# Per-head schedule of the GLA attention phase: norm, state, gate and value steps reordered, sample queries copied out, small decay tiles repacked

A Trainium2 kernel in Tile, reviewed for correctness before it was run.

## The reference

~~~python
import jax, jax.numpy as jnp
from jax import lax
import numpy as np
D_MODEL = 2048
BATCH = 1
SEQ = 512
DEPTH = 2
DEC_BATCH = 1
DEC_SEQ = 64
PAST_LEN = 128
CHUNK = 64
N_MIXERS = 2
N_GLA_LAYERS = (DEPTH + 1) // 2
N_CONV_LAYERS = DEPTH // 2
GLA_HEADS = 4
GLA_DK = D_MODEL // 2
GLA_DV = D_MODEL
GLA_DK_HEAD = GLA_DK // GLA_HEADS
GLA_DV_HEAD = GLA_DV // GLA_HEADS
GATE_RANK = 16
GATE_NORM = 16.0
GLA_IN = 2 * GLA_DK + 2 * GLA_DV + GATE_RANK
CONV_DIM = D_MODEL
CONV_WIDTH = 31
CONV_PAD = CONV_WIDTH - 1
CONV_IN = 3 * CONV_DIM
EPS = 1e-6
kernel_name = 'hybrid_gla_conformer_stream_step'
def _rmsnorm(x, g):
    x32 = x.astype(jnp.float32)
    y = x32 * lax.rsqrt(jnp.mean(x32 * x32, axis=-1, keepdims=True) + EPS)
    return (y * g.astype(jnp.float32)).astype(x.dtype)
def _layernorm(x, g, b):
    x32 = x.astype(jnp.float32)
    mu = jnp.mean(x32, axis=-1, keepdims=True)
    xc = x32 - mu
    y = xc * lax.rsqrt(jnp.mean(xc * xc, axis=-1, keepdims=True) + EPS)
    return (y * g.astype(jnp.float32) + b.astype(jnp.float32)).astype(x.dtype)
def _gla_recurrence(q, k, v, loga, s0):
    B, L, H, _ = q.shape
    dv = v.shape[-1]
    c = CHUNK if L >= CHUNK else L
    n = L // c
    def to_chunks(t):
        return t.reshape(B, n, c, H, t.shape[-1]).transpose(1, 0, 3, 2, 4)
    mask = jnp.tril(jnp.ones((c, c), dtype=bool))
    def step(S, inp):
        qc, kc, vc, ac = inp
        b = jnp.cumsum(ac, axis=-2)
        b_last = b[:, :, -1:, :]
        qe = qc * jnp.exp(b)
        ke = kc * jnp.exp(-b)
        att = jnp.where(mask, jnp.einsum('bhtd,bhsd->bhts', qe, ke), 0.0)
        o = jnp.einsum('bhts,bhsv->bhtv', att, vc) + jnp.einsum('bhtd,bhdv->bhtv', qe, S)
        kd = kc * jnp.exp(b_last - b)
        S = jnp.exp(b_last[:, :, 0, :])[..., None] * S + jnp.einsum('bhsd,bhsv->bhdv', kd, vc)
        return S, o
    S, o = lax.scan(step, s0, (to_chunks(q), to_chunks(k), to_chunks(v), to_chunks(loga)))
    o = o.transpose(1, 0, 3, 2, 4).reshape(B, L, H, dv)
    return o, S
def _gla_mixer(h, w_in, w_a2, b_a, g_norm, w_out, s0):
    B, L, _ = h.shape
    proj = h @ w_in
    q, k, v, r, a1 = jnp.split(
        proj, [GLA_DK, 2 * GLA_DK, 2 * GLA_DK + GLA_DV, 2 * GLA_DK + 2 * GLA_DV], axis=-1)
    loga = jax.nn.log_sigmoid((a1 @ w_a2 + b_a).astype(jnp.float32)) / GATE_NORM
    f32 = jnp.float32
    qh = q.astype(f32).reshape(B, L, GLA_HEADS, GLA_DK_HEAD) * (GLA_DK_HEAD ** -0.5)
    kh = k.astype(f32).reshape(B, L, GLA_HEADS, GLA_DK_HEAD)
    vh = v.astype(f32).reshape(B, L, GLA_HEADS, GLA_DV_HEAD)
    ah = loga.reshape(B, L, GLA_HEADS, GLA_DK_HEAD)
    o, s = _gla_recurrence(qh, kh, vh, ah, s0.astype(f32))
    o = o * lax.rsqrt(jnp.mean(o * o, axis=-1, keepdims=True) + EPS)
    o = o.reshape(B, L, GLA_DV) * g_norm.astype(f32)
    y = (o.astype(h.dtype) * jax.nn.silu(r)) @ w_out
    return y, s.astype(s0.dtype)
def _conv_mixer(h, w_in, b_in, conv_w, conv_b, ln_g, ln_b, w_out, buf):
    proj = h @ w_in + b_in
    a, ga, z = jnp.split(proj, [CONV_DIM, 2 * CONV_DIM], axis=-1)
    u = a * jax.nn.sigmoid(ga)
    u_ext = jnp.concatenate([buf.astype(u.dtype), u], axis=1)
    c = lax.conv_general_dilated(
        u_ext, conv_w[:, None, :], window_strides=(1,), padding='VALID',
        dimension_numbers=('NWC', 'WIO', 'NWC'), feature_group_count=CONV_DIM) + conv_b
    c = _layernorm(c, ln_g, ln_b)
    y = (jax.nn.silu(c) * jax.nn.silu(z)) @ w_out
    return y, u_ext[:, -CONV_PAD:, :]
def _trunk(x, gla_states, conv_bufs, norm_g, final_norm_g, gla_w_in, gla_w_a2, gla_b_a,
           gla_norm_g, gla_w_out, conv_w_in, conv_b_in, conv_w, conv_b, conv_ln_g,
           conv_ln_b, conv_w_out):
    new_gla, new_conv = [], []
    for i in range(DEPTH):
        h = _rmsnorm(x, norm_g[i])
        j = i // N_MIXERS
        if i % N_MIXERS == 0:
            y, s = _gla_mixer(h, gla_w_in[j], gla_w_a2[j], gla_b_a[j], gla_norm_g[j],
                              gla_w_out[j], gla_states[j])
            new_gla.append(s)
        else:
            y, s = _conv_mixer(h, conv_w_in[j], conv_b_in[j], conv_w[j], conv_b[j],
                               conv_ln_g[j], conv_ln_b[j], conv_w_out[j], conv_bufs[j])
            new_conv.append(s)
        x = x + y
    return _rmsnorm(x, final_norm_g), jnp.stack(new_gla), jnp.stack(new_conv)
def setup_inputs(seed: int = 0) -> dict:
    key = jax.random.key(seed)
    ks = jax.random.split(key, 20)
    n = jax.random.normal
    f = jnp.float32
    return {
        'x_prompt': n(ks[0], (BATCH, SEQ, D_MODEL), f),
        'x_sample': n(ks[1], (DEC_BATCH, DEC_SEQ, D_MODEL), f),
        'state_gla': 0.5 * n(ks[2], (N_GLA_LAYERS, DEC_BATCH, GLA_HEADS, GLA_DK_HEAD, GLA_DV_HEAD), f),
        'state_conv': 0.5 * n(ks[3], (N_CONV_LAYERS, DEC_BATCH, CONV_PAD, CONV_DIM), f),
        'norm_g': 1.0 + 0.02 * n(ks[4], (DEPTH, D_MODEL), f),
        'final_norm_g': 1.0 + 0.02 * n(ks[5], (D_MODEL,), f),
        'gla_w_in': n(ks[6], (N_GLA_LAYERS, D_MODEL, GLA_IN), f) * D_MODEL ** -0.5,
        'gla_w_a2': n(ks[7], (N_GLA_LAYERS, GATE_RANK, GLA_DK), f) * GATE_RANK ** -0.5,
        'gla_b_a': 0.1 * n(ks[8], (N_GLA_LAYERS, GLA_DK), f),
        'gla_norm_g': 1.0 + 0.02 * n(ks[9], (N_GLA_LAYERS, GLA_DV), f),
        'gla_w_out': n(ks[10], (N_GLA_LAYERS, GLA_DV, D_MODEL), f) * GLA_DV ** -0.5,
        'conv_w_in': n(ks[11], (N_CONV_LAYERS, D_MODEL, CONV_IN), f) * D_MODEL ** -0.5,
        'conv_b_in': 0.02 * n(ks[12], (N_CONV_LAYERS, CONV_IN), f),
        'conv_w': n(ks[13], (N_CONV_LAYERS, CONV_WIDTH, CONV_DIM), f) * CONV_WIDTH ** -0.5,
        'conv_b': 0.02 * n(ks[14], (N_CONV_LAYERS, CONV_DIM), f),
        'conv_ln_g': 1.0 + 0.02 * n(ks[15], (N_CONV_LAYERS, CONV_DIM), f),
        'conv_ln_b': 0.02 * n(ks[16], (N_CONV_LAYERS, CONV_DIM), f),
        'conv_w_out': n(ks[17], (N_CONV_LAYERS, CONV_DIM, D_MODEL), f) * CONV_DIM ** -0.5,
    }
def reference(x_prompt, x_sample, state_gla, state_conv, norm_g, final_norm_g, gla_w_in,
              gla_w_a2, gla_b_a, gla_norm_g, gla_w_out, conv_w_in, conv_b_in, conv_w, conv_b,
              conv_ln_g, conv_ln_b, conv_w_out):
    gla0 = jnp.zeros((N_GLA_LAYERS, x_prompt.shape[0], GLA_HEADS, GLA_DK_HEAD, GLA_DV_HEAD),
                     state_gla.dtype)
    conv0 = jnp.zeros((N_CONV_LAYERS, x_prompt.shape[0], CONV_PAD, CONV_DIM), state_conv.dtype)
    y_prompt, gla_p, conv_p = _trunk(
        x_prompt, gla0, conv0, norm_g, final_norm_g, gla_w_in, gla_w_a2, gla_b_a, gla_norm_g,
        gla_w_out, conv_w_in, conv_b_in, conv_w, conv_b, conv_ln_g, conv_ln_b, conv_w_out)
    y_sample, gla_s, conv_s = _trunk(
        x_sample, state_gla, state_conv, norm_g, final_norm_g, gla_w_in, gla_w_a2, gla_b_a,
        gla_norm_g, gla_w_out, conv_w_in, conv_b_in, conv_w, conv_b, conv_ln_g, conv_ln_b,
        conv_w_out)
    return (y_prompt, y_sample, gla_p, conv_p, gla_s, conv_s)
_drawn_inputs = setup_inputs
def setup_inputs(seed=0):
    import zlib
    import numpy as np
    out = dict(_drawn_inputs(seed))
    spreads = {}
    factors = {'final_norm_g': 2.74,
     'gla_norm_g': 5.071,
     'conv_b': 4.683,
     'conv_ln_g': 7.686,
     'conv_ln_b': 8.0}
    for name, (base, spread) in spreads.items():
        noise = np.random.default_rng([zlib.crc32(name.encode()), seed]).standard_normal(out[name].shape)
        drawn = base * np.exp(spread * noise) if base else spread * noise
        out[name] = __import__('jax').numpy.asarray(drawn.astype(out[name].dtype))
    for name, factor in factors.items():
        out[name] = (out[name] * factor).astype(out[name].dtype)
    return out
~~~

## The kernel before

This version passed the check below.

Parts that the change does not touch are left out, as marked.

~~~python
from contextlib import nullcontext
import numpy as np
import concourse.bacc as _bacc
import concourse.bass as bass
import concourse.mybir as mybir
from concourse.bass_utils import run_bass_kernel_spmd
from concourse.masks import make_identity
from concourse.tile import TileContext
F32 = mybir.dt.float32
F32R = mybir.dt.float32r
AF = mybir.ActivationFunctionType
ALU = mybir.AluOpType
PSUM = bass.MemoryType.PSUM
P = 128
D = 2048
KT = 16
TP = 512
TS = 64
T = TP + TS
HT = T // 2
H = 4
DKH = 256
DVH = 512
RANK = 16
EPS = 1e-6
PRIO = 400
WARM = 9
SQ_EARLY = 4
SIDE = 7
ZB = 8
Z_AFTER = (7,)
GN = 16.0
W = 31
PAD = 30
UX = PAD + TP + PAD + TS
CW = UX - PAD
S_OFF = PAD + TP + PAD
PC_G0, PC_G1, PC_GF, PC_BA, PC_GN = 0, 16, 32, 48, 56
PC_BIN, PC_CB, PC_LG, PC_LB, PC_CW = 72, 120, 136, 152, 168
PC_A = PC_CW
PC_ST = PC_CW + 16 * W
PC_N = PC_ST + 16 * PAD
def emit(nc, tc, x, wg, wa1, wa2, wgo, wc, wco, par, s0, y, sp_out, ss_out, cv_out):
# ... lines 44 to 55 left out
    def pool(name, bufs=1, **kw):
        cm = tc.tile_pool(name=name, bufs=bufs, **kw)
# ... lines 58 to 67 left out
    def psum_pool(key, name, bufs):
        psum[key] = tc.tile_pool(name=name, bufs=bufs, space=PSUM)
# ... lines 70 to 77 left out
    pr = cp.tile([P, PC_N], F32, name="pr")
    ident = cp.tile([P, P], F32, name="ident")
    onesr = cp.tile([P, P], F32R, name="onesr")
    ones = onesr.bitcast(F32)
    eps = cp.tile([P, 1], F32, name="eps")
# ... lines 83 to 85 left out
    def tmp(name, w=T, dt=F32):
        return s2.tile([P, w], dt, tag="s2", name=name)
# ... lines 88 to 92 left out
    def load_raw(src, half, name, p=None, tag="raw"):
        raw = (p or wraw).tile([P, 8, P], F32, tag=tag, name=name)
        state["dma"] = nc.sync.dma_start(raw, src[:, half * 8 : half * 8 + 8, :])
        return raw
    def to_unit(i, raw, w=8, src=None):
        hi = whl.tile([P, 8, P], F32R, tag="whi", name=f"whi{i}")
        lo = whl.tile([P, 8, P], F32R, tag="wlo", name=f"wlo{i}")
# ... lines 100 to 107 left out
    def plain_chunk(i, src, half):
# ... lines 109 to 111 left out
        raw = wraw.tile([P, 8, P], F32, tag="raw", name=f"raw{i}")
        hi = whl.tile([P, 8, P], F32R, tag="whi", name=f"whi{i}")
        lo = whl.tile([P, 8, P], F32R, tag="wlo", name=f"wlo{i}")
# ... lines 115 to 121 left out
    def plan_pair(w1, w2):
# ... lines 123 to 129 left out
        def u1(i):
            r1 = d["r1"]
            d["r2"] = r2 = load_raw(w2, 0, f"rawx{i}", wx["p"], "rawx")
            t2 = wx["p"].tile([P, 4, P], F32, tag="t2", name=f"t2_{i}")
# ... lines 134 to 175 left out
    def mm_k(ps, hi, lo, kk, k):
        st, sp = k == 0, k == KT - 1
        for j in range(2):
            nc.tensor.matmul(ps[j], hi[:, kk, :], ah[k][:, j * HT : (j + 1) * HT],
                             start=st, stop=False)
        for j in range(2):
            nc.tensor.matmul(ps[j], hi[:, kk, :], al[k][:, j * HT : (j + 1) * HT],
                             start=False, stop=False)
        for j in range(2):
            nc.tensor.matmul(ps[j], lo[:, kk, :], ah[k][:, j * HT : (j + 1) * HT],
                             start=False, stop=sp)
    def mm_chunk(ps, ci, half):
# ... lines 188 to 190 left out
    def new_slot(k, name):
        a = slot.tile([P, T], F32R, tag=f"ah{k}", name=f"{name}h{k}")
        b = slot.tile([P, T], F32R, tag=f"al{k}", name=f"{name}l{k}")
        return a, b
    LEAD = 4
    rot = {"n": 0}
    def bank(name):
        return psb.tile([P, 512], F32, tag="bank", name=name)[:, :HT]
    def main_tile(name):
        rot["n"] += 1
        if pool_s[0] is not None and rot["n"] % 3 == 0:
            return [pool_s[0].tile([P, 512], F32, tag="main", bufs=2, name=f"{name}_{j}")[:, :HT] for j in range(2)]
# ... lines 203 to 220 left out
    def make_ops(src1, src2, name, engs, plain=False):
        tags = {"A11": 0, "S2": 2, "S3": 4, "S1": 6}
        ops.clear()
        def put(n, h, src):
            t = []
            for part in "hl":
                if n in tags:
                    t.append(slot.tile([P, T], F32R, tag=f"a{part}{tags[n] + h}", name=f"{name}{n}{part}{h}"))
                else:
                    tag = "S4" if n == "A21" else n
                    t.append(wx[tag].tile([P, T], F32R, tag=f"{tag}{part}{h}", name=f"{name}{n}{part}{h}"))
# ... lines 232 to 254 left out
    def prod(dst, n, unit, o, start, stop):
        hi, lo = unit
        for k in range(4):
            a, b = (x[:, k % 2, :] for x in ops[n][k // 2])
            for i, (w, v) in enumerate(((hi, a), (hi, b), (lo, a))):
                nc.tensor.matmul(dst, w[:, o + k, :], v, start=start and k == 0 and i == 0,
                                 stop=stop and k == 3 and i == 2, skip_group_check=True)
    def plain8(dst, unit, start, stop, js=(0, 1)):
        hi, lo = unit
        for k in range(8):
            for i, (w, v) in enumerate(((hi, ah[8 + k]), (hi, al[8 + k]), (lo, ah[8 + k]))):
                for j in js:
                    nc.tensor.matmul(dst[j], w[:, k, :], v[:, j * HT : (j + 1) * HT],
                                     start=start[j] and k == 0 and i == 0, stop=stop[j] and k == 7 and i == 2,
                                     skip_group_check=True)
    def run_pair(c, f1, f2, addend, evac):
        c11, c21, c12 = (bank(f"c{n}_{f1}") for n in ("11", "21", "12"))
        pb = pool_s[0].tile([P, 512], F32, tag="main", bufs=2, name=f"cb_{f1}")[:, :HT]
# ... lines 273 to 308 left out
    def prod8(dst, n, unit, first):
        hi, lo = unit
        for k in range(8):
            a, b = operand(n, k)
            for i, (w, v) in enumerate(((hi, a), (hi, b), (lo, a))):
                nc.tensor.matmul(dst, w[:, k, :], v, start=first and k == 0 and i == 0,
                                 stop=k == 7 and i == 2, skip_group_check=True)
    def run_full(c, f1, f2, func, done, middle=None):
        c11, c12, c21 = (bank(f"d{n}_{f1}") for n in ("11", "12", "21"))
        pb = pool_s[0].tile([P, 512], F32, tag="main", bufs=2, name=f"db_{f1}")[:, :HT]
# ... lines 319 to 347 left out
    def run_plain(c, f1, f2, addend, evac):
# ... lines 349 to 351 left out
        for n in range(2):
            hi, lo = ready.pop(c + n)
            for k in range(8):
                for i, (w, p) in enumerate(((hi, 0), (hi, 1), (lo, 0))):
                    for j in range(2):
                        a = ops[f"A{j + 1}{k // 4 + 1}"][k % 4 // 2][p][:, k % 2, :]
                        nc.tensor.matmul(pst[n][j], w[:, k, :], a, start=k == 0 and i == 0, stop=False,
                                         skip_group_check=True)
            ensure(c + 5 + n)
# ... lines 361 to 364 left out
    def col_sums(dst, sqs, c0, c1):
# ... lines 366 to 371 left out
        for i, (w, sq) in enumerate(mms):
            nc.tensor.matmul(dst, w, sq[:, c0:c1], start=(i == 0), stop=(i == len(mms) - 1))
    def parts(src, name):
        hi, lo = tmp(f"{name}h", dt=F32R), tmp(f"{name}l", dt=F32R)
# ... lines 376 to 378 left out
    def rstd_from(sqs, n, name, c0=0, c1=T):
        w = c1 - c0
        v = tmp(f"v_{name}", w)
        yv = stat.tile([P, w], F32, tag="rs", name=f"rs_{name}", bufs=2)
        t = tmp(f"t_{name}", w)
        mt = pool_a[0].tile([P, 2, 512], F32, tag="acc", name=f"m_{name}") if pool_s[0] is None else None
        for j in range(w // HT):
            if mt is None:
                m = pool_s[0].tile([P, 512], F32, tag="ms", bufs=2, name=f"m_{name}{j}")
# ... lines 388 to 436 left out
    def last_u0(i, f):
        raw = load_raw(wco[f], 0, f"raw{i}")
        to_unit(i, raw)
        dt = (wraw if f == 15 else wx["p"]).tile([P, 8, P], F32R, tag="raw" if f == 15 else "rawx", name=f"d{f}")
# ... lines 441 to 448 left out
    def page(i, shape, name, dt=F32):
        return sp.tile(shape, dt, tag=i if isinstance(i, str) else f"pg{i}", name=name)
# ... lines 451 to 456 left out
    a1r = s2.tile([P, KT, RANK], F32, tag="s2", name="a1r")
# ... lines 458 to 474 left out
    warm = px.tile([P, 512], F32, tag="ms", bufs=2, name="warm")
    for _ in range(WARM):
        nc.tensor.matmul(warm[:, :P], ones, ones, start=True, stop=True)
    a1w = [page(6 + n, [P, 8, 96], f"a1w{n}", F32R) for n in range(2)]
    for half, aw in enumerate(a1w):
# ... lines 480 to 483 left out
    ssq = stat.tile([P, T], F32, tag="ssq", name="ssq0")
# ... lines 485 to 506 left out
    for half in range(2):
        for k in range(8 * half, 8 * half + 8):
            for a in (ah[k], al[k]):
                for j in range(2):
                    nc.tensor.matmul(psA[j][:96], a1w[half][:, k % 8, :], a[:, j * HT : (j + 1) * HT],
                                     start=(k == 0 and a is ah[k]), stop=(k == KT - 1 and a is al[k]))
        for b in range(2):
# ... lines 514 to 516 left out
    sqs = [ssq, tmp("ssq0b")]
    for k in range(KT):
        with tc.issue_after(split15) if k >= SQ_EARLY else nullcontext():
            add_sq(sqs[k // 8], xk(k)[:, 0, :], k % 8 == 0, f"x{k}", nc.gpsimd if k < 8 else nc.vector)
    nc.vector.tensor_tensor(ssq, ssq, sqs[1], ALU.add)
    a3f = s2.tile([96, T], F32, tag="s2", name="a3f")
    a3 = page(10, [96, T], "a3s", F32R)
    for j in range(2):
        nc.scalar.activation(a3f[:, j * HT : (j + 1) * HT], psA[j][:96], AF.Copy)
    q0r = []
    for b in range(2):
        t = tmp(f"q0r{b}")
        for j in range(2):
            nc.scalar.activation(t[:, j * HT : (j + 1) * HT], ps0[b][j], AF.Copy)
        q0r.append(t)
    wa2r = page(8, [96, 1024], "wa2r")
    with tc.issue_after(group1):
        nc.sync.dma_start(wa2r, wa2)
        nc.sync.dma_start(pr[:, PC_A:], par[:, PC_A:])
    w2 = page(9, [96, 1024], "w2s", F32R)
    nc.vector.tensor_copy(w2[:64], wa2r[:64])
    nc.vector.tensor_copy(w2[64:], wa2r[64:])
    nc.vector.tensor_tensor(w2[64:], wa2r[64:], w2[64:].bitcast(F32), ALU.subtract)
    nc.sync.dma_start(w2d, w2.bitcast(F32))
    rstd0 = rstd_from([parts(ssq, "ssx")], float(D), "x")
    nc.vector.tensor_tensor(a3f, a3f, rstd0[:96, :], ALU.mult)
    nc.scalar.activation(a3, a3f, AF.Copy)
    nc.vector.tensor_tensor(a3[32:64], a3f[32:64], a3[32:64].bitcast(F32), ALU.subtract)
    nc.sync.dma_start(a3d, a3.bitcast(F32))
    def evac_scaled(ps, dst):
        for j in range(2):
            js = slice(j * HT, (j + 1) * HT)
            nc.vector.tensor_tensor(dst[:, js], ps[j], rstd0[:, js], ALU.mult)
    def evac_copy(ps, dst, func=AF.Copy):
        for j in range(2):
            nc.scalar.activation(dst[:, j * HT : (j + 1) * HT], ps[j], func)
    for b in range(2):
        nc.vector.tensor_tensor(q0r[b], q0r[b], rstd0, ALU.mult)
        nc.sync.dma_start(pd[gla_first[0][b]], q0r[b])
    def to_pd(evac):
        def f(b, ps):
            t = tmp(f"p{b}")
            evac(ps, t)
            nc.sync.dma_start(pd[b], t)
        return f
    state["cap"] = base_o + 1
    run_groups(gla_first[1:2], to_pd(evac_scaled), 4)
    for k in range(KT):
        xn = xk(k)[:, 0, :]
        nc.vector.scalar_tensor_tensor(xn, xn, col(PC_G0, k), rstd0, ALU.mult, ALU.mult)
        if k < 8 and k % 2:
            nc.sync.dma_start(xnd[k // 2], xk(k - 1, 2)[:, :, HT:])
        split(k, xn, "n")
    xa = [(v[:, :, :HT], w[:, :, :HT], v[:, :, HT:], w[:, :, HT:])
          for v, w in ((xk(2 * h, 2), xk(8 + 2 * h, 2)) for h in range(4))]
    pages = ((6, 7, 11), (8, 9, 10), (0, 3, 1), (4, 2, 5))
    sums8.update((n, []) for n in ("S2", "S3", "S4"))
    for h in range(4):
        a11, a12, a21, a22 = xa[h]
        sub = nc.vector.tensor_tensor
        sub(a22, a21, a22, ALU.add)
        sub(a21, a11, a21, ALU.subtract)
        sub(a11, a22, a11, ALU.subtract)
        sub(a12, a12, a11, ALU.subtract)
        for n, i, src in zip(sums8, pages[h], (a11, a21, a12)):
            t = page(i, [P, 2, 2, HT], f"{n}_{h}", F32R)
            nc.scalar.activation(t[:, 0], src, AF.Copy)
            nc.vector.tensor_tensor(t[:, 1], src, t[:, 0].bitcast(F32), ALU.subtract)
            sums8[n].append(t)
    def second_half(k, src):
        h, l = ah[k][:, HT:], al[k][:, HT:]
        nc.scalar.activation(h, src, AF.Copy)
        nc.vector.tensor_tensor(l, src, h.bitcast(F32), ALU.subtract)
    run_groups(gla_first[2:], to_pd(evac_copy), 10)
    for k in range(8):
        second_half(k, xa[k // 2][3][:, k % 2, :])
    def restore():
        for h in range(4):
            t = tmp(f"a21_{h}").rearrange("p (k t) -> p k t", k=2)
            nc.sync.dma_start(t, xnd[h])
            for k in range(2):
                second_half(2 * h + k, t[:, k, :])
    def psum_split(hi, lo, ps):
        nc.scalar.activation(hi, ps, AF.Copy)
        nc.vector.tensor_tensor(lo, ps, hi.bitcast(F32), ALU.subtract)
    def to_tok(src, dst, sample, name):
        pt = px.tile([P, 512], F32, tag="ms", bufs=2, name=f"pt{name}")
        for i in range(4):
            nc.tensor.transpose(pt[:, i * P : (i + 1) * P], src[:, i * P : (i + 1) * P], ident)
        psum_split(dst[0], dst[1], pt.rearrange("p (i c) -> p i c", i=4))
        pt = px.tile([P, 512], F32, tag="ms", bufs=2, name=f"pu{name}")
        nc.tensor.transpose(pt[:TS, :P], src[:, TP:T], ident)
        psum_split(sample[0], sample[1], pt[:TS, :P])
    def to_dram(b, t):
        nc.sync.dma_start(pd[b], t)
    def v_done(b, t):
        h, vt = b // 12, b % 12 - 4
        vs = [s2.tile([P, 4, P], F32R, tag="s2", name=f"v{b}_{n}") for n in range(2)]
        us = sp.tile([P, 2, P], F32R, tag="vs", name=f"vs{b}", bufs=2)
        to_tok(t, vs, (us[:TS, 0], us[:TS, 1]), f"v{b}")
        for n, u in enumerate(vs):
            dst = vd[h, n][:, :, vt * P : (vt + 1) * P]
            nc.sync.dma_start(dst[:, :4, :], u.bitcast(F32))
            nc.sync.dma_start(dst[:TS, 4, :], us[:TS, n].bitcast(F32))
    for i, (b, n) in enumerate(gla_pairs):
        run_full(base_p + 7 * i, b, b + 1, AF.Silu if n == "r" else AF.Copy, v_done if n == "v" else to_dram,
                 restore if i == len(gla_pairs) - 1 else None)
    sums8.clear()
    pools.pop().__exit__(None, None, None)
    big = pool("big", 1)
    gp = pool("gp")
    def load(b):
        t = tmp(f"ld{b}")
        nc.sync.dma_start(t, pd[b])
        return t
    hd = {}
    def decay(h):
        d = hd[h]
        a3, w2 = (tmp(f"{n}_{h}", dt=F32R) for n in ("a3", "w2"))
        nc.gpsimd.dma_start(a3[:96, :], a3d)
        nc.gpsimd.dma_start(w2[:96, : 2 * P], w2d[:, 2 * h * P : 2 * (h + 1) * P])
        c2 = gp.tile([P, 2, T], F32, tag="qk", name=f"c2_{h}", bufs=3)
        eq = gp.tile([P, 2, T], F32, tag="qk", name=f"eq{h}", bufs=3)
        for dt in range(2):
            f = 2 * h + dt
            for j in range(2):
                pz = px.tile([P, 512], F32, tag="ms", bufs=2, name=f"pz{f}_{j}")
                nc.tensor.matmul(pz[:, :HT], w2[:96, dt * P : (dt + 1) * P], a3[:96, j * HT : (j + 1) * HT],
                                 start=True, stop=True)
                nc.vector.tensor_scalar(eq[:, dt, j * HT : (j + 1) * HT], pz[:, :HT], col(PC_BA, f), -1.0,
                                        ALU.add, ALU.mult)
        nc.scalar.activation(c2, eq, AF.Abs)
        nc.scalar.activation(c2, c2, AF.Exp, scale=-1.0)
        nc.scalar.activation(c2, c2, AF.Ln, bias=1.0)
        nc.vector.scalar_tensor_tensor(eq, eq, 0.0, c2, ALU.max, ALU.add)
        for dt in range(2):
            for i in range(5):
                n = P if i < 4 else TS
                ts = slice(i * P, i * P + n)
                nc.vector.tensor_tensor_scan(c2[:, dt, ts], ones[:, :n], eq[:, dt, ts], 0.0, ALU.mult, ALU.add)
        sm = gp.tile([P, 2, 16], F32, tag="sm", name=f"sm{h}", bufs=2)
        km = gp.tile([P, 2, 5], F32, tag="km", name=f"km{h}", bufs=2)
        ee = gp.tile([P, 2, 6], F32, tag="ee", name=f"ee{h}", bufs=2)
        r = sm[:, :, 0:4]
        tt = sm[:, :, 4:8]
        m = sm[:, :, 8:13]
        nc.vector.tensor_copy(r, c2[:, :, 63:TP:P])
        nc.vector.tensor_copy(tt, c2[:, :, 127:TP:P])
        for i in (2, 1, 0):
            nc.vector.tensor_tensor(tt[:, :, i : i + 1], tt[:, :, i : i + 1], tt[:, :, i + 1 : i + 2], ALU.add)
        nc.vector.tensor_tensor(m[:, :, 0:4], r, tt, ALU.subtract)
        nc.vector.tensor_scalar(m[:, :, 4:5], c2[:, :, T - 1 : T], -1.0, None, ALU.mult)
        nc.scalar.activation(km, m, AF.Exp, scale=1.0 / GN)
        o = 0
        for i in range(3):
            nc.vector.tensor_tensor(ee[:, :, o : o + 3 - i], m[:, :, i + 1 : 4],
                                    m[:, :, i : i + 1].broadcast_to([P, 2, 3 - i]), ALU.subtract)
            o += 3 - i
        nc.scalar.activation(ee, ee, AF.Exp, scale=-1.0 / GN)
        for dt in range(2):
            cv = c2[:, dt, :TP].rearrange("p (i t) -> p i t", i=4)
            nc.vector.tensor_tensor(cv, cv, r[:, dt, :].unsqueeze(2).broadcast_to([P, 4, P]), ALU.subtract)
        nc.scalar.activation(eq, c2, AF.Exp, scale=-1.0 / GN)
        nc.scalar.activation(c2, c2, AF.Exp, scale=1.0 / GN)
        d.update(eq=eq, ek=c2, km=km, ee=ee)
    def qk(h, name, dt):
        t = load(blk(h, name, dt))
        e = hd[h]["eq" if name == "q" else "ek"][:, dt, :]
        nc.vector.scalar_tensor_tensor(e, t, DKH ** -0.5 if name == "q" else 1.0, e, ALU.mult, ALU.mult)
    def causal(ap, n):
        nc.gpsimd.affine_select(out=ap, in_=ap, compare_op=ALU.is_ge, fill=0.0, base=0,
                                pattern=[[1, n]], channel_multiplier=-1)
    def products(a, b):
        return ((a[0], b[0]), (a[0], b[1]), (a[1], b[0]))
    OFFS = [0, 512, 896, 1152, 1280]
    def attention(h):
        d = hd[h]
        q, k = d["eq"], d["ek"]
        att = [gp.tile([P, 1344], F32R, tag=f"at{n}", name=f"at{n}{h}") for n in ("hi", "lo")]
        eo = 0
        first = None
        for i in range(5):
            n = TP - i * P if i < 4 else TS
            w = min(n, P)
            pa = px.tile([P, 512], F32, tag="ms", bufs=2, name=f"pa{h}_{i}")
            for dt in range(2):
                ins = nc.tensor.matmul(pa[:w, :w], k[:, dt, i * P : i * P + w], q[:, dt, i * P : i * P + w],
                                 start=(dt == 0), stop=(dt == 1)).ins
                first = first or ins
            if i < 3:
                for dt in range(2):
                    qs = tmp(f"qs{h}_{i}{dt}")
                    nc.vector.tensor_tensor(
                        qs[:, : n - P].rearrange("p (j t) -> p j t", t=P),
                        q[:, dt, (i + 1) * P : TP].rearrange("p (j t) -> p j t", t=P),
                        d["ee"][:, dt, eo : eo + 3 - i].unsqueeze(2).broadcast_to([P, 3 - i, P]), ALU.mult)
                    nc.tensor.matmul(pa[:, P:n], k[:, dt, i * P : (i + 1) * P], qs[:, : n - P],
                                     start=(dt == 0), stop=(dt == 1))
                eo += 3 - i
            o = OFFS[i]
            psum_split(att[0][:w, o : o + n], att[1][:w, o : o + n], pa[:w, :n])
            for t in att:
                causal(t[:w, o : o + w], w)
        d["att"] = att
        kd = [gp.tile([P, 5, DKH], F32R, tag=f"kd{n}", name=f"kd{n}{h}") for n in ("hi", "lo")]
        for dt in range(2):
            kt = tmp(f"kd{h}{dt}")
            for i in range(5):
                n = P if i < 4 else TS
                nc.scalar.activation(kt[:, i * P : i * P + n], k[:, dt, i * P : i * P + n], AF.Copy,
                                     scale=d["km"][:, dt, i : i + 1])
            js = slice(dt * P, (dt + 1) * P)
            to_tok(kt, [t[:, :4, js] for t in kd], [t[:TS, 4, js] for t in kd], f"kd{h}{dt}")
        d["kd"] = kd
        return first
    def output(h):
        d = hd[h]
        q, att, v = d["eq"], d["att"], d["v"]
        d["s0"] = s0t = gp.tile([P, 2, DVH], F32, tag="s0", name=f"s0_{h}")
        nc.sync.dma_start(s0t, s0[:, 2 * h : 2 * h + 2, :])
        ob = big.tile([P, 4, T], F32, tag="big", name=f"o{h}")
        sq = stat.tile([P, T], F32, tag="ssq", name=f"osq{h}")
        pairs = products(v, att)
        first = None
        for vt in range(4):
            vc = slice(vt * P, vt * P + P)
            po = px.tile([P, 512], F32, tag="ms", bufs=2, name=f"po{h}{vt}")
            for i in range(4):
                for n, (a, b) in enumerate(pairs):
                    ins = nc.tensor.matmul(po[:, i * P : TP], a[:, i, vc], b[:, OFFS[i] : OFFS[i] + TP - i * P],
                                           start=(i == 0 and n == 0), stop=(i == 3 and n == 2),
                                           skip_group_check=True).ins
                    first = first or ins
            nc.scalar.activation(ob[:, vt, :TP], po, AF.Copy)
            po = px.tile([P, 512], F32, tag="ms", bufs=2, name=f"pq{h}{vt}")
            for dt in range(2):
                nc.tensor.matmul(po[:, :TS], s0t[:, dt, vt * P : (vt + 1) * P], q[:, dt, TP:T],
                                 start=(dt == 0), stop=False)
            for n, (a, b) in enumerate(pairs):
                nc.tensor.matmul(po[:, :TS], a[:TS, 4, vc], b[:TS, 1280:1344], start=False, stop=(n == 2))
            nc.vector.tensor_copy(ob[:, vt, TP:T], po[:, :TS])
            add_sq(sq, ob[:, vt, :], vt == 0, f"o{h}{vt}")
        d.update(o=ob, sq=sq)
        return first
    def norm(h):
        ob, sq = hd[h]["o"], hd[h]["sq"]
        rs = rstd_from([parts(sq, f"sso{h}")], float(DVH), f"o{h}")
        for vt in range(4):
            nc.vector.scalar_tensor_tensor(ob[:, vt, :], ob[:, vt, :], col(PC_GN, 4 * h + vt), rs,
                                           ALU.mult, ALU.mult)
    def states(h):
        d = hd[h]
        km, v, s0t = d["km"], d["v"], d["s0"]
        pairs = products(d["kd"], v)
        for dt in range(2):
            dc = slice(dt * P, (dt + 1) * P)
            for sample in range(2):
                ps = px.tile([P, 512], F32, tag="ms", bufs=2, name=f"pS{h}{dt}{sample}")
                tiles = [(4, TS)] if sample else [(i, P) for i in range(4)]
                for m, (i, r) in enumerate(tiles):
                    for n, (a, b) in enumerate(pairs):
                        nc.tensor.matmul(ps, a[:r, i, dc], b[:r, i, :], start=(m == 0 and n == 0),
                                         stop=(m == len(tiles) - 1 and n == 2))
                if sample:
                    nc.vector.scalar_tensor_tensor(s0t[:, dt, :], s0t[:, dt, :], km[:, dt, 4:5], ps,
                                                   ALU.mult, ALU.add)
                    nc.sync.dma_start(ss_out[:, 2 * h + dt, :], s0t[:, dt, :])
                else:
                    so = tmp(f"so{h}{dt}")
                    nc.scalar.activation(so[:, :DVH], ps, AF.Copy)
                    nc.sync.dma_start(sp_out[:, 2 * h + dt, :], so[:, :DVH])
    def rblk(h, vt, ps=None):
        if ps is None:
            t = load(blk(h, "r", vt))
        else:
            t = tmp(f"r{h}{vt}")
            evac_copy(ps, t, AF.Silu)
        ob = hd[h]["o"]
        (nc.vector if h == 3 else nc.gpsimd).tensor_tensor(ob[:, vt, :], ob[:, vt, :], t, ALU.mult)
        if h < 3:
            nc.sync.dma_start(spill[4 * h + vt], ob[:, vt, :])
    def start_head(h):
        hd[h] = {}
        decay(h)
    def scores(h):
        for n in "qk":
            for dt in range(2):
                qk(h, n, dt)
        return attention(h)
    def values(h):
        hd[h]["v"] = v = [gp.tile([P, 5, DVH], F32R, tag=f"v{n}", name=f"v{n}{h}") for n in ("hi", "lo")]
        for n in range(2):
            nc.gpsimd.dma_start(v[n][:, :4, :], vd[h, n][:, :4, :])
            nc.gpsimd.dma_start(v[n][:TS, 4, :], vd[h, n][:TS, 4, :])
    def gates(h):
        for vt in range(4 if h < 3 else 1):
            rblk(h, vt)
    def heads_evac(b, ps):
        if b > blk(3, "r", 0):
            rblk(3, b - blk(3, "r", 0), ps)
            return
        for j in range(2):
            t = gp.tile([P, HT], F32, tag="ev", name=f"p{b}_{j}", bufs=2)
            nc.scalar.activation(t, ps[j], AF.Silu if b >= blk(2, "r", 0) else AF.Copy)
            nc.sync.dma_start(pd[b][:, j * HT : (j + 1) * HT], t)
    def tile(i, ins=None):
        with tc.issue_after(ins) if ins is not None else nullcontext():
            run_groups(gla_last[i : i + 1], heads_evac, base_l + 2 * i)
    start_head(0)
    tile(0)
    values(0)
    for h in range(H):
        pa = scores(h)
        if h:
            norm(h - 1)
            gates(h - 1)
        if h < 3:
            start_head(h + 1)
        if h == 0:
            tile(1)
        tile(2 * h + 2, pa)
        po = output(h)
        states(h)
        if h < 3:
            values(h + 1)
            tile(2 * h + 3, po)
    norm(3)
    gates(3)
    tile(9, po)
    pools.pop().__exit__(None, None, None)
    big3 = pool("big3", 1)
    def big_tile(g, name):
        if g == 0:
            return big.tile([P, 4, T], F32, tag="big", name=name)
        return big3.tile([P, 4, T], F32, tag=f"big{g}", name=name)
    def pair_pools():
        wx["p"] = pool("sxw")
        wx["A12"] = pool("sxa")
        wx["A22"] = wx["S4"] = pool("sxb")
        state["cap"] = 1 << 30
    def close_pair_pools(cap):
        state["cap"] = cap
        for _ in range(3):
            pools.pop().__exit__(None, None, None)
    pair_pools()
    ug = []
    for g in range(3):
        t = big_tile(g + 1, f"u{g}")
        for j in (0, 2):
            k = 4 * g + j
            nc.sync.dma_start(t[:, j : j + 2, :], spill[k : k + 2].rearrange("k p t -> p k t"))
        ug.append(t)
    sums = make_ops(lambda h: ug[0][:, 2 * h : 2 * h + 2, :], lambda h: ug[1][:, 2 * h : 2 * h + 2, :], "u",
                    (nc.vector, nc.vector), True)
    for k in range(8, 12):
        split(k, ug[2][:, k - 8, :], "u")
    for k in range(12, 16):
        split(k, hd[3]["o"][:, k - 12, :], "u")
    x1b = {0: big_tile(0, "x1_0")}
    ssq1 = stat.tile([P, T], F32, tag="ssq", name="ssq1")
    def go_addend(f):
        xr = tmp(f"xr{f}")
        nc.sync.dma_start(xr, x[:, f, :])
        return xr
    def go_evac(f, ps, xr):
        if f % 4 == 0 and f:
            x1b[f // 4] = big_tile(f // 4, f"x1_{f}")
        d = x1b[f // 4][:, f % 4, :]
        for j in range(2):
            js = slice(j * HT, (j + 1) * HT)
            nc.vector.tensor_tensor(d[:, js], ps[j], xr[:, js], ALU.add)
        nc.sync.dma_start(x1d[f], d)
        add_sq(ssq1, d, f == 0, f"x1{f}")
    run_plain(base_o, 0, 1, go_addend, go_evac)
    sums()
    for f in range(2, 16, 2):
        if f == 14:
            state["cap"] = base_c + 4
        run_pair(base_o + 3 * f - 2, f, f + 1, go_addend, go_evac)
    close_pair_pools(base_co + 1)
    lp = pool("lp")
    lz = pool("lz")
    for f in range(16):
        scaled_split(f, x1b[f // 4][:, f % 4, :], col(PC_G1, f), "h1")
    rstd1 = rstd_from([parts(ssq1, "ss1")], float(D), "x1")
    psum_close("e")
    pa_ = psum_pool("a", "psa", 2)
    pool_s[0] = None
    pool_a[0] = pa_
    cst = lp.tile([P, 16, 2 * PAD], F32, tag="cst", name="cst")
    cb = {}
    csum = stat.tile([P, T], F32, tag="ssq", name="csum")
    sg = {}
    zt = {}
    ux = {}
    ln = {}
    def evac1(ps, dst):
        with tc.high_priority(offset=PRIO):
            for j in range(2):
                js = slice(j * HT, (j + 1) * HT)
                ins = nc.vector.tensor_tensor(dst[:, js], ps[j], rstd1[:, js], ALU.mult).ins
        return ins
    def conv(f):
        half = CW // 2
        u = ux[f]
        acc = pa_.tile([P, 2, 512], F32, tag="acc", name=f"acc{f}")
        a = acc[:, :, :half]
        if f % 4 == 0:
            cb[f // 4] = big_tile(f // 4, f"c_{f}")
        c = cb[f // 4][:, f % 4, :]
        def v3(ap):
            return ap.rearrange("p (h t) -> p h t", h=2)
        def cw(w):
            return col(PC_CW, f * W + w)
        nc.scalar.activation(a, v3(u[:, :CW]), AF.Identity, bias=col(PC_CB, f), scale=cw(0))
        side = None
        for w in range(1, 1 + SIDE):
            t = lp.tile([P, CW], F32, tag="side" if w == 1 else "prod", name=f"sd{f}_{w}")
            nc.scalar.activation(t, u[:, w : w + CW], AF.Copy, scale=cw(w))
            if side is None:
                side = t
            else:
                nc.gpsimd.tensor_tensor(side, side, t, ALU.add)
        for w in range(1 + SIDE, W - 1):
            nc.vector.scalar_tensor_tensor(a, v3(u[:, w : w + CW]), cw(w), a, ALU.mult, ALU.add)
            if w == W - 6 and SIDE:
                nc.vector.tensor_tensor(a, a, v3(side), ALU.add)
        w = W - 1
        for lo, hi, o in ((0, half, 0), (half, TP, half), (S_OFF - PAD, CW, TP)):
            b, p0 = (0, lo) if hi <= half else (1, lo - half)
            nc.vector.scalar_tensor_tensor(c[:, o : o + hi - lo], u[:, w + lo : w + hi], cw(w),
                                           acc[:, b, p0 : p0 + hi - lo], ALU.mult, ALU.add)
        if f == 0:
            nc.gpsimd.tensor_copy(csum, c)
        else:
            nc.gpsimd.tensor_tensor(csum, csum, c, ALU.add)
    def conv_evac(b, ps):
        f = b % 16
        if b < 16:
            u = lp.tile([P, UX], F32, tag="ux", name=f"ux{f}", bufs=3)
            ux[f] = u
            nc.gpsimd.memset(u[:, :PAD], 0.0)
            nc.scalar.activation(u[:, PAD + TP : S_OFF], pr[:, PC_ST + f * PAD : PC_ST + (f + 1) * PAD], AF.Copy)
            g = sg.pop(f)
            with tc.high_priority(offset=PRIO):
                for j in range(2):
                    nc.vector.tensor_tensor(ps[j], ps[j], rstd1[:, j * HT : (j + 1) * HT], ALU.mult)
                for j, lo, hi, o in ((0, 0, HT, PAD), (1, HT, TP, PAD + HT), (1, TP, T, S_OFF)):
                    nc.vector.scalar_tensor_tensor(u[:, o : o + hi - lo], ps[j][:, lo - j * HT : hi - j * HT],
                                                   col(PC_BIN, f), g[:, lo:hi], ALU.add, ALU.mult)
            nc.scalar.activation(cst[:, f, :PAD], u[:, TP : TP + PAD], AF.Copy)
            nc.scalar.activation(cst[:, f, PAD:], u[:, UX - PAD :], AF.Copy)
            conv(f)
            if f == 15:
                centre(0, 2)
        elif b < 32:
            t = tmp(f"g{f}")
            evac1(ps, t)
            nc.scalar.activation(t, t, AF.Sigmoid, bias=col(PC_BIN, 16 + f))
            sg[f] = t
        else:
            t = lz.tile([P, T], F32, tag="z", name=f"z{f}", bufs=ZB)
            ins = evac1(ps, t)
            nc.scalar.activation(t, t, AF.Silu, bias=col(PC_BIN, 32 + f))
            zt[f] = t
            if b == cin[cin.index(15) + 3]:
                with tc.issue_after(ins):
                    centre(2, 16)
# ... lines 985 to 990 left out
    def centre(f0, f1):
        if f0 == 0:
            nc.sync.dma_start(cv_out, cst)
            ln["mean"] = mean = stat.tile([P, T], F32, tag="rs", name="mean", bufs=2)
            m = pa_.tile([P, 2, 512], F32, tag="acc", name="mean_ps")
# ... lines 996 to 1002 left out
    def layernorm():
        sq = [stat.tile([P, T], F32, tag="ssq", name="csq0"), tmp("csq1")]
# ... lines 1005 to 1023 left out
    ssq2 = stat.tile([P, T], F32, tag="ssq", name="ssq2")
# ... lines 1025 to 1078 left out
def build():
    nc = _bacc.Bacc("TRN2", target_bir_lowering=False, num_devices=1)
    def inp(name, shape):
        return nc.dram_tensor(name, shape, F32, kind="ExternalInput").ap()
    def out(name, shape):
        return nc.dram_tensor(name, shape, F32, kind="ExternalOutput").ap()
# ... lines 1085 to 1107 left out
def kernel(x_prompt, x_sample, state_gla, state_conv, norm_g, final_norm_g, gla_w_in, gla_w_a2, gla_b_a,
# ... lines 1109 to 1135 left out
    return (
        np.ascontiguousarray(yt[:TP]).reshape(1, TP, D),
        np.ascontiguousarray(yt[TP:]).reshape(1, TS, D),
        stt("sp"),
        np.ascontiguousarray(cv[:PAD]).reshape(1, 1, PAD, D),
# ... lines 1141 to 1144 left out
~~~

## The change

The change frees the large scaled-query buffer of a head as soon as its scores are done, by copying the 64 sample columns that `output` still needs into a small `qs` tile. The next head's decay then brings the count of live `qk` tiles to two instead of three. Each head's norm and gates move into its own iteration, so the output buffer is normalised, gated and spilled before the next head's scores. To pay for the new tile, `sm` drops to one buffer, and `km` and `ee` become two views of one `ke` tile.

~~~diff
--- before.py
+++ after.py
@@ -653,11 +653,11 @@
             for i in range(5):
                 n = P if i < 4 else TS
                 ts = slice(i * P, i * P + n)
                 nc.vector.tensor_tensor_scan(c2[:, dt, ts], ones[:, :n], eq[:, dt, ts], 0.0, ALU.mult, ALU.add)
-        sm = gp.tile([P, 2, 16], F32, tag="sm", name=f"sm{h}", bufs=2)
-        km = gp.tile([P, 2, 5], F32, tag="km", name=f"km{h}", bufs=2)
-        ee = gp.tile([P, 2, 6], F32, tag="ee", name=f"ee{h}", bufs=2)
+        sm = gp.tile([P, 2, 13], F32, tag="sm", name=f"sm{h}")
+        ke = gp.tile([P, 2, 11], F32, tag="ke", name=f"ke{h}", bufs=2)
+        km, ee = ke[:, :, :5], ke[:, :, 5:]
         r = sm[:, :, 0:4]
         tt = sm[:, :, 4:8]
         m = sm[:, :, 8:13]
         nc.vector.tensor_copy(r, c2[:, :, 63:TP:P])
@@ -716,8 +716,10 @@
             o = OFFS[i]
             psum_split(att[0][:w, o : o + n], att[1][:w, o : o + n], pa[:w, :n])
             for t in att:
                 causal(t[:w, o : o + w], w)
+        d["qs"] = gp.tile([P, 2, TS], F32, tag="qs", name=f"qsm{h}")
+        nc.vector.tensor_copy(d["qs"], q[:, :, TP:])
         d["att"] = att
         kd = [gp.tile([P, 5, DKH], F32R, tag=f"kd{n}", name=f"kd{n}{h}") for n in ("hi", "lo")]
         for dt in range(2):
             kt = tmp(f"kd{h}{dt}")
@@ -730,9 +732,9 @@
         d["kd"] = kd
         return first
     def output(h):
         d = hd[h]
-        q, att, v = d["eq"], d["att"], d["v"]
+        q, att, v = d["qs"], d["att"], d["v"]
         d["s0"] = s0t = gp.tile([P, 2, DVH], F32, tag="s0", name=f"s0_{h}")
         nc.sync.dma_start(s0t, s0[:, 2 * h : 2 * h + 2, :])
         ob = big.tile([P, 4, T], F32, tag="big", name=f"o{h}")
         sq = stat.tile([P, T], F32, tag="ssq", name=f"osq{h}")
@@ -749,9 +751,9 @@
                     first = first or ins
             nc.scalar.activation(ob[:, vt, :TP], po, AF.Copy)
             po = px.tile([P, 512], F32, tag="ms", bufs=2, name=f"pq{h}{vt}")
             for dt in range(2):
-                nc.tensor.matmul(po[:, :TS], s0t[:, dt, vt * P : (vt + 1) * P], q[:, dt, TP:T],
+                nc.tensor.matmul(po[:, :TS], s0t[:, dt, vt * P : (vt + 1) * P], q[:, dt, :],
                                  start=(dt == 0), stop=False)
             for n, (a, b) in enumerate(pairs):
                 nc.tensor.matmul(po[:, :TS], a[:TS, 4, vc], b[:TS, 1280:1344], start=False, stop=(n == 2))
             nc.vector.tensor_copy(ob[:, vt, TP:T], po[:, :TS])
@@ -826,23 +828,20 @@
     tile(0)
     values(0)
     for h in range(H):
         pa = scores(h)
-        if h:
-            norm(h - 1)
-            gates(h - 1)
         if h < 3:
             start_head(h + 1)
         if h == 0:
             tile(1)
         tile(2 * h + 2, pa)
         po = output(h)
+        norm(h)
         states(h)
         if h < 3:
+            tile(2 * h + 3, po)
             values(h + 1)
-            tile(2 * h + 3, po)
-    norm(3)
-    gates(3)
+        gates(h)
     tile(9, po)
     pools.pop().__exit__(None, None, None)
     big3 = pool("big3", 1)
     def big_tile(g, name):
~~~

## The check

The check is the build for the chip, then a run in the instruction-level simulator with its race detector on. The run must end, and the outputs must be finite and agree with the reference within bounds. The ways it can end:

A. it passes
B. a data race: two accesses to the same memory (SBUF, PSUM or DRAM) that nothing orders, a PSUM bank conflict among them
C. a semaphore race: a wait that different increments can meet, or an increment or clear that is not ordered with a wait and can change what the wait sees
D. deadlock or hang: instructions wait on each other for ever, whether the build finds the cycle, the simulator stops, or the run times out
E. NaN or inf turns up in an output or on the way
F. wrong values: finite, but they differ from the reference by more than the check allows
G. a read of memory that was never written or still holds another tile's data, or an access out of bounds
H. the build refuses the kernel: no space, an operand or instruction that the hardware rules do not allow, or a check of the builder such as low-precision accumulation
I. the chip stops the program with an error

## The review, before the run

**Query columns.** `nc.vector.tensor_copy(d["qs"], q[:, :, TP:])` follows both `qk(h, "q", dt)` calls, because `scores` runs them before `attention`. It therefore copies the scaled queries. `q[:, :, TP:]` is `[P, 2, 64]`, exactly the shape of `qs`, and the copy is fp32 to fp32. `output` reads `q[:, dt, :]`, the same 64 values as the old `q[:, dt, TP:T]`. No other line of `output` uses `q`. The tag `qs` has one slot: it is written in `attention(h)` and last read in `output(h)`, which precedes `attention(h+1)`.

**`qk`, three slots.** Head h holds `eq` and `c2`. Before, `eq` lived until `output(h)`, so `start_head(h+1)` brought the count to three. Now both end inside `attention(h)`, so the peak in code order is two. This side is looser than before.

**`sm`, one slot.** `r`, `tt` and `m` are columns 0:4, 4:8 and 8:13, so 13 columns suffice. Every reader is inside `decay(h)`, and the next first write is in `decay(h+1)`.

**`ke`, two slots.** `km` is columns 0:5 and `ee` 5:11, which are six: 3 + 2 + 1 from the loop. All six are written before `activation(ee, ee, ...)` reads them. The last reader of `ke_h` is `states(h)`. `ke_{h+2}` is first written in `start_head(h+2)`, in iteration h+1 after `scores(h+1)`, so at most two are live. The strided views resemble the ones `sm` already had.

**`big`, one slot.** `o{h}` now runs through `output`, `norm`, `gates` and the `spill` DMA. `output(h+1)` comes later in the code, so its first write waits for that DMA. `states` does not touch `ob`, so placing `norm(h)` before it changes no value. The `osq` tile's lifetime shortens.

**DRAM order through `pd`.** The danger in moving `gates(h)` is loading an r block before its tile stores it. Previously `gates(0)`, `gates(1)` and `gates(2)` followed tiles 3, 5 and 7. They still do, because `tile(2 * h + 3, po)` now precedes `values(h + 1)` and `gates(h)`. `gates(3)` followed `tile(8)` and still does. `scores(h+1)` still follows `tile(2h+3)`. The `run_groups` calls keep the order 0 to 9, so the weight prefetch and bank rotation are unchanged.

**Head 3.** `heads_evac` calls `rblk(3, ...)` inside `tile(9, po)`. `output(3)`, `norm(3)` and `gates(3)` all precede it, so `hd[3]["o"]` exists and is normalised.

**Other single-slot tags.** `s0` runs from `output(h)` to `states(h)`, `kd` from `attention(h)` to `states(h)`, and `v` from `values(h)` to `states(h)`. `values(h+1)` is later still. No temporary in `s2` or `ms` stays live across the new position of `norm`. Code order therefore remains a feasible slot order, and the `issue_after` edges from `pa` and `po` point forward. No slot cycle appears.

**PSUM.** `norm` takes `ms` tiles one after another, as before. The `pq` group's start and stop flags are untouched.

**Numerics.** Every expression keeps its operands and operation order.

**Least trusted: SBUF space.** Assuming padding to 32 bytes per partition, `sm`, `km` and `ee` took 2·128 + 2·64 + 2·64 = 512 bytes. The new `sm`, `ke` and `qs` take 128 + 2·96 + 512 = 832. Pool `gp` grows by about 320 bytes per partition. The Trainium skill's SBUF page gives about 208 KiB usable per partition on trn2. The buffer counts of `s2`, `whl` and `wraw` are in omitted lines, so the slack cannot be computed. The repacking of the small tiles suggests a tight budget that was fitted deliberately. `gp` closes before `big3` opens, so later phases are not enlarged.

Chances: A 0.85, B 0.02, C 0.01, D 0.02, E 0.005, F 0.015, G 0.01, H 0.065, I 0.005.

Forecast: A

## The result

The version passed the check.

## An earlier try

An earlier version of this change produced NaN or inf:

~~~text
NonfiniteError: pd_59 has 73728 nan elements, 100%
~~~

From that version to this one:

~~~diff
--- before.py
+++ after.py
@@ -831,22 +831,22 @@
         pa = scores(h)
         if h < 3:
             start_head(h + 1)
         if h == 0:
             tile(1)
         tile(2 * h + 2, pa)
         po = output(h)
         norm(h)
         states(h)
+        if h < 3:
+            tile(2 * h + 3, po)
+            values(h + 1)
         gates(h)
-        if h < 3:
-            values(h + 1)
-            tile(2 * h + 3, po)
     tile(9, po)
     pools.pop().__exit__(None, None, None)
     big3 = pool("big3", 1)
     def big_tile(g, name):
         if g == 0:
             return big.tile([P, 4, T], F32, tag="big", name=name)
         return big3.tile([P, 4, T], F32, tag=f"big{g}", name=name)
     def pair_pools():
         wx["p"] = pool("sxw")
~~~

## Which parts matter

Each of these was run through the same check:

- the change without its part at lines 657 to 659 (from `sm = gp.tile([P, 2, 16], F32, tag="sm", name=f"sm{h}", bufs=2)`) of the kernel before: was refused by the build ("ValueError: Not enough space for pool "gp" with 61.25 kb per partition, max_allocated=0 in MemoryType.SB. There was 61.09375 kb per partition left /   Pool allocated at kernel.py:58 /   line 1131, in kernel: r = run_bass_kernel_spmd(build(), [feeds], core_ids=[0]).results[0]")
- the change without its part at lines 734 to 734 (from `q, att, v = d["eq"], d["att"], d["v"]`) of the kernel before: was refused by the build ("AssertionError: matmul output free dimension mismatch: expected 576 (rhs free dimension), but got 64 /   line 1131, in kernel: r = run_bass_kernel_spmd(build(), [feeds], core_ids=[0]).results[0] /   line 1100, in build: emit(nc, tc, *args)")

## Why

**Gate blocks in DRAM.** `rblk` gets its gate with `t = load(blk(h, "r", vt))`, and `load` reads `pd[b]`. The late tiles store into the same array: `nc.sync.dma_start(pd[b][:, j * HT : (j + 1) * HT], t)` in `heads_evac`. Tile derives the order of the two from code order. A load written first has no store to wait for, and only the later store is held back.

The earlier try decides this point. It called `gates(h)`, then `values(h + 1)`, then `tile(2 * h + 3, po)`, and failed with "pd_59 has 73728 nan elements, 100%". 73728 is 128 × 576, one whole block, as expected of a block read before any store. Moving the tile ahead of `gates(h)` cured it.

In the passing version `gates(0)`, `gates(1)` and `gates(2)` follow tiles 3, 5 and 7, as in the kernel before. `gates(3)` loads only block 0 and follows `tile(8)`. The other three blocks of head 3 come from PSUM inside `tile(9, po)`.

The same edit also swapped `tile` and `values`. That swap cannot be the cure: the passing kernel before had `values(h + 1)` first, and `values` reads `vd`, not `pd`.

**SBUF space.** Without the repacking the build refused `gp`: 61.25 kb wanted, 61.09375 kb left, which is 160 bytes over. With 32-byte padding, `sm`, `km` and `ee` cost 256 + 128 + 128 = 512 bytes, and `sm` and `ke` cost 128 + 192 = 320. The saving is 192 bytes, so about 32 bytes remain.

Dropping the second `sm` buffer saves 128 bytes and merging `km` with `ee` saves 64, so by this arithmetic neither would have been enough alone (not run). Cutting `sm` from 16 to 13 columns saves nothing after padding.

**One `sm` buffer.** `r`, `tt` and `m` are views of `sm`, and every reader stands inside `decay(h)`. A reader in `attention` would have tied the single slot to a later phase.

**`ke` lifetime.** `km` is read up to `states(h)`. The third `ke` is first written in `start_head(2)`, in trip h = 1 and after `states(0)`, so two slots suffice.

**Sample queries.** The copy into `qs` stands after `nc.vector.scalar_tensor_tensor(e, t, DKH ** -0.5 if name == "q" else 1.0, e, ALU.mult, ALU.mult)` has turned `eq` into scaled queries. Copied before that, it would hold bare decay factors and give finite wrong values (not run). With `output` left on `d["eq"]`, the build refused "expected 576 (rhs free dimension), but got 64", because the matmul now takes the whole row.

**Output buffer.** `big` has one slot. `norm(h)`, `gates(h)` and the `spill` store all stand before `output(h+1)` writes it. `states(h)` never touches `ob`, so putting `norm(h)` ahead of it changes no value.

**Not settled.** The runs do not name the head of `pd_59`, and `blk` and `gla_last` are left out. The printed code points to head 2: `heads_evac` applies `AF.Silu` only from `blk(2, "r", 0)` on, so if blocks are numbered head by head, as `h, vt = b // 12, b % 12 - 4` suggests, the late tiles do not supply the gates of heads 0 and 1, and `gates(3)` stood after `tile(8)` in that try too. The runs also do not show whether the schedule is faster.

## On a chip

The Trainium skill's ScalarE page gives `Exp` a 400 ULP table budget, and nothing shown says whether the simulator reproduces that error, so the margin of the decay factors on a chip stays open. No chip run or timing is shown.

## The review in hindsight

The forecast was right, and two steps carried it. The paragraph on `pd` named the danger as "loading an r block before its tile stores it" and counted `gates` against tiles 3, 5, 7 and 8. The earlier try failed in just that way when the tile came second.

The place given least trust, SBUF space, was also well chosen. The estimate of 320 bytes of growth agrees with the refused build: 512 bytes for `qs` less 192 saved by the repacking. The slack it could not compute works out at about 32 bytes.

One step was thinner than it looked. The `pd` order was closed by likeness to the old schedule and not by naming which tile stores which r block. The definitions needed for that are left out, and the old order had passed, so the inference was sound.

## What to carry to other kernels

When steps that meet through a DRAM array are reordered under Tile, list each load and its store in code order. A load written ahead of its store is not made to wait, and here it read a whole block that the simulator still held as NaN. When a tile is added to a nearly full pool, count padded bytes per tag times buffers: here dropping a buffer and merging two small tiles saved space, while trimming columns inside the padding saved none.
